# A change to a kernel

A Trainium2 kernel in raw Bass. Each change is traced through the code before it is run; then its result is given, and at the end why.

## The inputs

From the reference program:

~~~python
D_MODEL = 1024
BATCH = 1
SEQ = 512
DEPTH = 1
EPS = 1e-6
N_MOD = 6
CONV_WIDTH = D_MODEL
CONV_KERNEL = 31
MLSTM_HEADS = 4
MLSTM_HEAD_DIM = D_MODEL // MLSTM_HEADS
MLSTM_WIDTH = MLSTM_HEADS * MLSTM_HEAD_DIM
QK_CONV = 4
CHUNK = 64
D_FF = ((8 * D_MODEL + 3 * 256 - 1) // (3 * 256)) * 256
N_GLU = 2 * CONV_WIDTH
N_QK = 2 * MLSTM_WIDTH
N_V = MLSTM_WIDTH
N_O = MLSTM_WIDTH
N_IF = 2 * MLSTM_HEADS
N_MERGE = 2 * D_MODEL
N_IN = N_GLU + N_QK + N_V + N_O + N_IF + N_MERGE
IN_SPLITS = (N_GLU, N_GLU + N_QK, N_GLU + N_QK + N_V, N_GLU + N_QK + N_V + N_O,
             N_GLU + N_QK + N_V + N_O + N_IF)
F_BIAS_OFFSET = N_GLU + N_QK + N_V + N_O + MLSTM_HEADS
DEPTH_2 = 2
N_MIXERS = 3
BLOCK = 128
ROPE_THETA = 500000.0
ROPE_FRAC = 4
NEG_INF = -1e30
A_HEADS = 8
A_QK_DIM = 128
A_ROPE_DIM = A_QK_DIM // ROPE_FRAC
A_NOPE_DIM = A_QK_DIM - A_ROPE_DIM
A_V_DIM = 128
A_KV_RANK = 256
IDX_HEADS = 16
IDX_DIM = 64
TOPK_MAX = 256
B_HEADS = 16
B_KV_HEADS = 4
B_WINDOW = 128
def setup_inputs(seed=0):
    out = dict(first_inputs(seed))
    for name, value in second_inputs(seed + 1).items():
        if name != "x":
            out[name + "_2"] = value
    return out
def setup_inputs(seed=0):
    import zlib
    import numpy as np
    out = dict(_drawn_inputs(seed))
    spreads = {}
    factors = {'conv_dw_b': 5.385,
     'conv_ln_b': 8.0,
     'b_conv_pw': 5.262,
     'qk_conv_b': 8.0,
     'mlstm_norm_g': 3.018,
     'g_mem_2': 8.0,
     'g_final_2': 8.7,
     'a_kv_norm_2': 8.0,
     'b_sinks_2': 30.759,
     'f_conv_b_2': 17.639,
     'g_ffn_2': 8.0}
    for name, (base, spread) in spreads.items():
        noise = np.random.default_rng([zlib.crc32(name.encode()), seed]).standard_normal(out[name].shape)
        drawn = base * np.exp(spread * noise) if base else spread * noise
        out[name] = __import__('jax').numpy.asarray(drawn.astype(out[name].dtype))
    for name, factor in factors.items():
        out[name] = (out[name] * factor).astype(out[name].dtype)
    return out
~~~

## The kernel

This version passes the check below. Parts that the changes do not touch are left out, as marked.

~~~python
from contextlib import ExitStack
import concourse.bass as bass
import concourse.mybir as mybir
import numpy as np
F32 = mybir.dt.float32
F32R = mybir.dt.float32r
I32 = mybir.dt.int32
ACT = mybir.ActivationFunctionType
ALU = mybir.AluOpType
AX = mybir.AxisListType.X
P = 128
T = 512
TB = T // P
D = 1024
DT = D // P
HEADS = 4
KW = 31
QW = 4
FF = 2816
FT = FF // P
# ... lines 21 to 23 left out
IDX_HEADS = 16
TOPK = 128
B_HEADS = 16
EPS = 1e-6
NEG = -1e30
OUTSIDE = -3.0e38
# ... lines 30 to 35 stand in the diff
STAGES = [
    ("glu", 8), ("qk", 8), ("gates", 1), ("v", 4), ("o", 4),
    ("merge_mlstm", 4), ("merge_conv", 4), ("conv_pw", 4), ("mix_out", 4),
    ("a_mem", 2), *ffn_stages(0), ("a_idx", 4), ("a_keys", 1), ("a_kv", 1), ("a_qmem", 1), ("a_q", 4), ("a_uk", 1), ("a_uv", 1),
    ("a_out", 8), *ffn_stages(1),
    ("b_mem", 2), ("b_q", 4), ("b_k", 1), ("b_v", 1), ("b_qmem", 1), ("b_out", 8), *ffn_stages(2),
]
NO_SLOT = {"a_mem", "b_mem"}
PIECES = {"a_mem": 0, "b_mem": 0, "a_keys": 4, "a_uk": 2, "gates": 2, **{f"ffn{k}_up{half}": 2 for k in range(3) for half in range(2)}}
SPLIT = {"a_out", "b_out", "glu", "qk", "a_q", "a_idx", "a_keys", "a_kv", "a_qmem", "b_q", "b_k", "b_v", "b_qmem", "gates", "v", "o", "merge_mlstm", "merge_conv", "conv_pw", "mix_out"} | {name for k in range(3) for name, _ in ffn_stages(k)}
def job_table():
    first, loaded, split, before, n, count = {}, {}, [], [], 0, [0, 0]
    for name, jobs in STAGES:
        first[name] = n
        for j in range(jobs):
            count[n % 2] += 16 * PIECES.get(name, 1)
            loaded[n] = count[n % 2]
            before.append(sum(split[n % 2::2]))
            split.append(name in SPLIT)
            n += 1
    return first, loaded, split, before
# ... lines 57 to 68 left out
COLUMNS = [("b_ada", 48), ("c", 8), ("norm_mix_g", 8), ("b_glu", 16), ("b_qk", 16), ("b_o", 8), ("b_merge", 16),
           ("dw_w", DT * KW), ("dw_b", 8), ("ln_g", 8), ("ln_b", 8), ("b_pw", 8), ("qk_w", 16 * QW), ("qk_b", 16),
           ("mlstm_g", 8), ("norm_ffn_g", 8), ("final_g", 8), ("g_mix", 16), ("g_ffn", 16), ("g_mem", 8),
           ("g_last", 8), ("kv_g", 2), ("fconv_w", 2 * FT * 3), ("fconv_b", 2 * FT), ("sinks", B_HEADS),
           ("b_if", 1)]
COL, NCOL = {}, 0
# ... lines 75 to 86 left out
def constants():
# ... lines 88 to 90 left out
    for name, half, heads in (("rot32", 16, 1), ("rot64", 8, 2)):
# ... lines 92 to 115 left out
    for name, rot, period in (("inv32", 32, P), ("inv64", 16, 64)):
        inv = np.float32(500000.0) ** (-np.arange(0, rot, 2, dtype=np.float32) / np.float32(rot))
        col = np.zeros((P, 1), np.float32)
# ... lines 119 to 151 left out
def build(nc, io):
    ctx = ExitStack()
    with ctx:
# ... lines 155 to 159 left out
        xT = sb("xT", [P, DT, T])
# ... lines 161 to 166 left out
        rstd = sb("rstd", [P, T])
        square = sb("square", [P, 2, T])
# ... lines 169 to 230 left out
        hid = [split_region("hid_hi", HALVES[0][1], T)]
# ... lines 232 to 235 left out
        RING = 4
# ... lines 237 to 264 left out
        banks = [ctx.enter_context(nc.psum_tensor(f"bank{i}", [P, T], F32)) for i in range(8)]
# ... lines 266 to 274 left out
        S = {n: sem(n) for n in (
            "start_ready mix_square0 mix_square1 rows_inverse rows_spread half_upper half_lower rows_ready "
            "mem_square mem_ready x_in ada_rows_done ada_rows_copied ada_first_done ada_begun ada_summed ada_copied ada_cols_done "
            "gates_zero gate_cum gate_ready cols_in cons_in consts_in pos_in vbias_in vbias_sums mem_in out_written pads_zero silu_c_ready modg_ready angle_ready "
            "square_ready square_used root_ready norm_ready norm_scaled norm_hi hid_hi_ready hid_ready sig_ready qk_raw conv4_begun conv4_ready conv_begun conv_taken "
            "softplus_ready g_turned decay_ready g_cols_ready nm_ready em_ready "
# ... lines 281 to 287 left out
        def col(name, i):
            return cols[:, COL[name] + i:COL[name] + i + 1]
# ... lines 290 to 295 left out
        def con(name, n=P, p=P):
            return cons[0:p, CON[name]:CON[name] + n]
# ... lines 298 to 300 left out
        SIZE = {name: (OUT_K * P if name in ("a_out", "b_out") else DT * 2 * P) for name in SPLIT}
# ... lines 302 to 327 left out
        TILES_BEFORE, NORM_NO = {}, {}
# ... lines 329 to 349 left out
        def norm_root(act, name):
            tiles, w = NORM_TILES[name]
            act.wait_ge(S["square_used"], TILES_BEFORE[name] + tiles)
            if TILES_BEFORE[name]:
                act.wait_ge(S["norm_ready"], TILES_BEFORE[name])
            out = root(name)[:, 0:w]
            nc.scalar.activation(out, banks[4][:, 0:w], ACT.Sqrt, bias=con("eps", 1)).then_inc(S["root_ready"], 1)
# ... lines 357 to 370 left out
        def late_upper(act, norm, name, j):
            n = LATE_TILES[norm] + j
            act.wait_ge(S["resid_ready"], n + 1)
            nc.scalar.activation(h_split[0][:, j, :], banks[2 * one(name, j)[0]][:], ACT.Identity,
                                 scale=late_gain(norm, j)).then_inc(S["late_hi"], 1)
# ... lines 376 to 393 left out
        def late_dve(dve, steps, norm, name, gate=None):
# ... lines 395 to 443 left out
            mean = con("mean_d") if tiles == DT else con("mean_r")
# ... lines 445 to 450 left out
                                 stop=(c == tiles - 1)).then_inc(S["square_used"], 1)
        def norm_dve(dve, steps, name, src, dst, gain, shift=None):
            tiles, w = NORM_TILES[name]
            dve.wait_ge(S["root_ready"], NORM_NO[name] + 1)
            inv = root(name)[:, 0:w]
            steps.did(nc.vector.reciprocal(inv, inv))
            steps.settle()
            for c in range(tiles):
                ins = nc.vector.scalar_tensor_tensor(out=dst[:, c, 0:w], in0=src[:, c, 0:w], scalar=gain(c),
                                                     in1=inv, op0=ALU.mult, op1=ALU.mult)
                if shift is not None:
                    steps.did(ins)
                    steps.settle()
                    ins = nc.vector.tensor_scalar(dst[:, c, 0:w], dst[:, c, 0:w], shift(c), None, ALU.add)
                ins.then_inc(S["norm_ready"], 1)
# ... lines 466 to 469 left out
        def norm_dve_split(dve, steps, name, src, gain, shift=None):
# ... lines 471 to 479 left out
            def lower(c):
# ... lines 481 to 489 left out
                ins.then_inc(S["norm_ready"], 1)
# ... lines 491 to 495 left out
        def a_groups():
            for hd in range(A_HEADS):
                for b in range(TB):
                    n = (b + 1) * P
                    mask = con("causal_bias") if b == 0 else chosen_at(b)
                    yield dict(b=b, n=n, scores=[(n, tile(hd)[:, b * P:(b + 1) * P], k_heads[:, hd, 0:n])], mask=mask,
                               scale=P ** -0.5, heads=[(0, n)], out=[part[:, hd, :] for part in out_split["a_out"]],
# ... lines 503 to 534 left out
        def _(sp):
            w_in = io["w_in"].rearrange("(c p) n -> p c n", p=P)
            sp.dma_start(cols[:], io["columns"]).then_inc(S["cols_in"], 16)
            sp.dma_start(cons[:, 0:EARLY_CONSTS], io["constants"][:, 0:EARLY_CONSTS]).then_inc(S["cons_in"], 16)
            def fetch(name, kc, width, pieces, i, u, p):
                for lo, hi, src in pieces:
                    sp.dma_start(slot(p, kc, width)[:, :, lo:hi], src[:, :, 2 * i + u, :]).then_inc(weights_in[p], 16)
            def load(name, kc, width, pieces, also=None):
# ... lines 543 to 551 left out
                for i, u, p, use in pairs(sp, name, first):
                    if split:
                        sp.wait_ge(lo_ready[p], SPLITS_BEFORE[n0 + u] + i)
                    else:
                        sp.wait_ge(product_done[p], use)
# ... lines 557 to 559 left out
            def slot_free(n):
                p = n % 2
                before = slot_before(n)
                if JOB_SPLIT[before]:
                    sp.wait_ge(lo_ready[p], SPLITS_BEFORE[n])
                else:
                    sp.wait_ge(product_done[p], before // 2 + 1)
            def cut(w, lo, hi, n):
                return w[:, :, lo:hi].rearrange("p c (j n) -> p c j n", n=n)
            def load_one(name, j, kc, width, pieces):
                p, use = one(name, j)
                slot_free(FIRST[name] + j)
                for lo, hi, src in pieces:
                    sp.dma_start(slot(p, kc, width)[:, :, lo:hi], src).then_inc(weights_in[p], 16)
# ... lines 574 to 580 left out
            def load_glu(j):
# ... lines 582 to 584 left out
                sp.dma_start(slot(p, 1, DT * 2 * P)[:, 0, :], io["w_glu"][j]).then_inc(weights_in[p], 16)
            for half in range(2):
                sp.dma_start(xT[:, 4 * half:4 * half + 4, :].rearrange("p a b -> p (a b)"),
                             io["x"][:, 4 * T * half:4 * T * (half + 1)]).then_inc(x_first_in[half], 16)
            load_glu(0)
            for c in range(DT):
                sp.dma_start(ada_first[c], io["w_ada_first"][c]).then_inc(ada_first_in[c], 16)
            load_glu(1)
            sp.dma_start(cons[:, EARLY_CONSTS:], io["constants"][:, EARLY_CONSTS:]).then_inc(S["consts_in"], 16)
# ... lines 594 to 596 left out
            sp.wait_ge(S["gates_zero"], 1)
# ... lines 598 to 603 left out
            sp.wait_ge(S["num_ready"], HEADS)
            sp.wait_ge(S["den_ready"], HEADS)
            sp.dma_start(memT, io["mem"].rearrange("(c p) t -> p c t", p=P)).then_inc(S["mem_in"], 16)
            sp.wait_ge(S["num_ready"], HEADS)
            sp.dma_start(pos_int, io["positions"]).then_inc(S["pos_in"], 16)
            load("conv_pw", DT, 2 * P, [(0, 2 * P, cut(io["w_conv_pw"][0].rearrange("(c p) n -> p c n", p=P), 0, D, 2 * P))])
            load("mix_out", DT, 2 * P, [(0, 2 * P, cut(io["w_out"][0].rearrange("(c p) n -> p c n", p=P), 0, D, 2 * P))])
            def load_mem(k):
                if k:
                    sp.wait_ge(S["hid_ready"], 2 + FT * (k + 1))
                else:
                    sp.wait_ge(S["gated"], DT)
                sp.dma_start(mem_weights[k], io["w_mem_kv_2"][k].rearrange("(c p) n -> p c n", p=P)).then_inc(S["mem_weights_in"], 16)
            load_mem(0)
            load_ffn(0, io["w_ffn_up"][0], io["w_ffn_down"][0])
            w_a = io["a_w_in_2"][0].rearrange("(c p) n -> p c n", p=P)
# ... lines 620 to 632 left out
            sp.wait_ge(S["uk_pad_zero"], 1)
            uk = io["a_w_uk_2"][0].rearrange("(c p) h n -> p c h n", p=P)
            for c in range(2):
                sp.dma_start(slot(p, 2, D).rearrange("p c (h n) -> p c h n", n=P)[:, c, :, 32:P], uk[:, c]).then_inc(weights_in[p], 16)
            load_one("a_uv", 0, 2, D, [(0, D, io["a_w_uv_2"][0].rearrange("(c p) h n -> p c (h n)", p=P))])
            out_of = lambda w: cut(w.rearrange("(c p) n -> p c n", p=P), 0, D, P)
            load("a_out", OUT_K, P, [(0, P, out_of(io["a_w_out_2"][0]))])
            load_ffn(1, io["f_w_up_2"][0], io["f_w_down_2"][0])
            load_mem(1)
            w_b = io["b_w_in_2"][0].rearrange("(c p) n -> p c n", p=P)
            load("b_q", DT, 2 * P, [(0, 2 * P, cut(w_b, 0, D, 2 * P))])
            for name, lo in (("b_k", D), ("b_v", D + 2 * P), ("b_qmem", D + 4 * P)):
# ... lines 645 to 654 stand in the diff
                w = slot(p, kc, width)
                for m in range(tiles):
                    for c in range(kc):
                        last = nc.tensor.matmul(banks[2 * p + m][:], w[:, c, m * P:(m + 1) * P], rhs(c),
                                                start=(c == 0), stop=(c == kc - 1))
                last.then_inc(product_done[p], 1)
# ... lines 661 to 671 left out
            def stage_mean(norm, tiles):
                before, left = TILES_BEFORE[norm], DT - tiles
                pe.wait_ge(S["root_ready"], NORM_NO[norm])
                pe.wait_ge(S["square_used"], before + left)
                nc.tensor.matmul(banks[4][:], con("mean_d"), rstd[:], start=True, stop=False)
                for c in range(left, DT):
                    pe.wait_ge(S["square_ready"], before + c + 1)
                    nc.tensor.matmul(banks[4][:], con("mean_d"), square[:, c % 2, :], start=False,
                                     stop=(c == DT - 1)).then_inc(S["square_used"], 1)
            def late_mean(norm):
                k = LATE_NO[norm]
                pe.wait_ge(S["late_sums"], k + 1)
                if norm == "a_mix":
                    nc.tensor.matmul(banks[6][:], con("mean_d"), square[:, 1, :], start=True, stop=True)
                nc.tensor.matmul(banks[4][:], con("mean_d"), rstd[:], start=True, stop=True).then_inc(S["late_mean"], 1)
            def split_job(p, kc, width, rhs, waits, tiles=2, split=None, between=(), late=None):
                between = list(between)
                w = [(split or w_split)[p][:, part, 0:kc * width].rearrange("p (c n) -> p c n", n=width) for part in range(2)]
# ... lines 690 to 702 left out
            def split_product(name, kc, width, rhs, waits, tiles=2, also=None, norm=None, split=None):
                def turn(i, u, p, use):
                    pe.wait_ge(lo_ready[p], SPLITS_BEFORE[FIRST[name] + u] + i + 1)
                    pe.wait_ge(bank_free[p], use + 1)
                    split_job(p, kc, width, rhs, waits if u == 0 else None, tiles, split)
                    if also:
                        also(i, u, p)
                stage(name, turn, norm, tiles)
# ... lines 711 to 745 left out
            def spread_rows(bank, rows, w):
                for q in range(4):
                    last = nc.tensor.matmul(bank[:, q * w:(q + 1) * w], quarter[:, q * P:(q + 1) * P], rows[:, 0:w], start=True, stop=True)
                return last
# ... lines 750 to 753 left out
            for c in range(DT):
                pe.wait_ge(S[("mix_square0", "mix_square1")[c % 2]], c // 2 + 1)
                for q in range(4):
                    last = nc.tensor.matmul(banks[4][32 * q:32 * q + 32, 0:P], con("mean_d")[:, 32 * q:32 * q + 32], square[:, c % 2, q * P:(q + 1) * P],
                                            start=(c == 0), stop=(c == DT - 1))
                last.then_inc(S["square_used"], 1)
# ... lines 760 to 792 left out
            def first_part(c, m):
                if m == 0:
                    pe.wait_ge(S["norm_ready"], c + 1)
# ... lines 796 to 800 left out
            for c in range(DT + 2):
                if c < DT:
                    shift_scale(c)
                if c == 0:
                    pe.wait_ge(S["pads_zero"], 1)
                    pe.wait_ge(S["rows_inverse"], 1)
                    spread_rows(banks[5], rstd, P).then_inc(S["rows_spread"], 1)
# ... lines 808 to 930 left out
            quarter_sums(banks[4], con("mean_d"), conv, DT, P).then_inc(S["row_sums"], 1)
            def mean_spread():
                pe.wait_ge(S["rows_ready"], 1)
                spread_rows(banks[4], square[:, 0, :], P).then_inc(S["rows_spread"], 1)
            def inverse_spread():
                pe.wait_ge(S["rows_inverse"], 2)
                spread_rows(banks[6], square[:, 1, :], P).then_inc(S["rows_spread"], 1)
            later = lambda: None
            split_job(start_next("merge_conv", 1), DT, 2 * P, h_parts, None, between=[mean_spread] + [later] * 7)
            def squared_deviation(c):
                pe.wait_ge(S["ln_square"], c + 1)
                return xT[:, c, :]
            quarter_sums(banks[5], con("mean_d"), squared_deviation, DT, P).then_inc(S["row_sums"], 1)
            split_job(start_next("merge_conv", 2), DT, 2 * P, h_parts, None, between=[later] * 3 + [inverse_spread] + [later] * 4)
            split_job(start_next("merge_conv", 3), DT, 2 * P, h_parts, None)
            for j in range(4):
                split_job(start_next("conv_pw", j), DT, 2 * P, lambda c, part: conv_split[part][:, c, :], ("conv_lo_ready", 0) if j == 0 else None)
                if j == 1:
                    pe.wait_ge(S["mem_square"], 1)
                    quarter_sums(banks[5], con("mean_d"), lambda c: mem_squares[:, c * MEM:(c + 1) * MEM], DT, MEM // 4).then_inc(S["row_sums"], 1)
                if j == 2:
                    pe.wait_ge(S["rows_inverse"], 3)
                    spread_rows(banks[6], square[:, 0, :], MEM // 4).then_inc(S["rows_spread"], 1)
# ... lines 954 to 968 left out
            split_product("mix_out", DT, 2 * P, lambda c, part: mixed_split[part][:, c, :], ("mixed_lo_ready", 0))
            memory_kv("a_mem", 0, lambda: stage_mean("ffn0", 2))
            def ffn(k):
                for half, (t0, n) in enumerate(HALVES):
                    name = f"ffn{k}_up{half}"
                    if half or k == 0:
# ... lines 975 to 982 stand in the diff
                    if n >= 2:
                        pe.wait_ge(S["rot_sin_ready"], n - 1)
                    nc.tensor.matmul(banks[4 + n % 2][0:rows, :], con(name, rows, rows), tile(t)[0:rows, :],
                                     start=True, stop=True).then_inc(S["rot_ready"], 1)
                return [lambda n=done + k, t=t: step(n, t) for k, t in enumerate(tiles)]
            def rotate(tiles, name, rows, done):
                for step in rotations(tiles, name, rows, done):
                    step()
            def attend(k):
# ... lines 992 to 998 left out
                def turn(g):
# ... lines 1000 to 1003 left out
                    for j, at in enumerate(blocks):
                        last = nc.tensor.transpose(banks[6 + (g0 + g) % 2][:, j * P:(j + 1) * P], probs[:, (g0 + g) % RING, at:at + P],
                                                   con("ident"))
# ... lines 1007 to 1053 left out
            pe.wait_ge(S["root_ready"], NORM_NO["kv"] + 1)
# ... lines 1055 to 1082 left out
            ffn(1)
# ... lines 1084 to 1087 left out
            for b in range(TB):
                last = nc.tensor.matmul(banks[4][:, b:b + 1], rstd[0:1, b * P:(b + 1) * P], con("one", 1, 1), start=True, stop=True)
# ... lines 1090 to 1095 left out
            w = [w_split[p][:, part, :].rearrange("p (c n) -> p c n", n=2 * P) for part in range(2)]
# ... lines 1097 to 1107 left out
            for kv in range(4):
                pe.wait_ge(S["rope_ready"], 26 + kv // 2 + 1)
                if kv >= 2:
                    pe.wait_ge(S["dup_ready"], kv - 1)
                nc.tensor.matmul(banks[6 + kv % 2][:], con("dup_hi" if kv % 2 else "dup_lo"), tile(KEYS[kv // 2]),
                                 start=True, stop=True).then_inc(S["dup_made"], 1)
            pe.wait_ge(S["dup_ready"], 4)
            pe.wait_ge(S["rope_ready"], 28)
            attend(2)
# ... lines 1117 to 1122 stand in the diff
            for p in range(2):
                act.sem_inc(bank_free[p], 1)
            act.sem_inc(S["hid_ready"], 2)
            act.wait_ge(S["cols_in"], 16)
            nc.scalar.activation(silu_c[:], cols[:, COL["c"]:COL["c"] + DT], ACT.Silu).then_inc(S["silu_c_ready"], 1)
            act.sem_inc(S["square_ready"], DT)
            act.wait_ge(S["cons_in"], 16)
            nc.scalar.activation(small[:, 112:113], con("eps", 1), ACT.Sqrt)
            for c in range(0, DT, 2):
                if c % 4 == 0:
                    act.wait_ge(x_first_in[c // 4], 16)
                if c >= 2:
                    act.wait_ge(S["square_used"], c - 1)
                nc.scalar.activation(square[:, 0, :], xT[:, c, :], ACT.Square).then_inc(S["mix_square0"], 1)
            act.wait_ge(S["square_used"], DT)
            nc.scalar.activation(rstd[:, 0:P], banks[4][:, 0:P], ACT.Sqrt, bias=con("eps", 1)).then_inc(S["root_ready"], 1)
            act.dma_start(v_bias, io["v_bias"]).then_inc(S["vbias_in"], 16)
            def split_job(n):
# ... lines 1141 to 1144 left out
                nc.scalar.activation(split_of(JOB_STAGE[n], p)[:, 0, 0:size], slot(p, 1, size)[:, 0, :], ACT.Copy).then_inc(hi_ready[p], 1)
# ... lines 1146 to 1152 left out
            def split_ahead(name, take=None, last_first=False):
                turns = JOBS[name] // 2
                for i, u, p, use in pairs(act, name, 0, turns - 1):
                    if name in SPLIT:
# ... lines 1157 to 1159 left out
                        nc.scalar.activation(split_of(name, p)[:, 0, 0:size], slot(p, 1, size)[:, 0, :], ACT.Copy).then_inc(hi_ready[p], 1)
# ... lines 1161 to 1172 left out
            def squares(norm, tiles=1):
                nc.scalar.activation(small[:, 112 + NORM_NO[norm]:113 + NORM_NO[norm]], con("eps", 1), ACT.Sqrt)
                def take(i, u, p, use):
                    act.wait_ge(bank_free[p], use + 2)
                    for m in range(tiles):
                        n = i * (2 * tiles) + (TILES_BEFORE[norm] + u * tiles + m)
                        act.wait_ge(S["square_used"], n - 1)
                        nc.scalar.activation(square[:, (u * tiles + m) % 2, :], xT[:, i * (2 * tiles) + (u * tiles + m), :],
                                             ACT.Square).then_inc(S["square_ready"], 1)
# ... lines 1182 to 1185 left out
            def take_rows(c):
# ... lines 1187 to 1189 left out
                nc.scalar.activation(ada_rows[:, c % 2, :], banks[3][:, 0:2 * P], ACT.Copy).then_inc(S["ada_rows_copied"], 1)
# ... lines 1191 to 1195 left out
            def split_halves(name, j):
# ... lines 1197 to 1201 left out
                for lo, ready in ((0, S["half_upper"]), (size // 2, hi_ready[p])):
                    nc.scalar.activation(w_split[p][:, 0, lo:lo + size // 2], slot(p, 1, size)[:, 0, lo:lo + size // 2], ACT.Copy).then_inc(ready, 1)
# ... lines 1204 to 1207 left out
            for hd in range(HEADS):
                nc.scalar.activation(ada_sums[:, 0:2 * P], v_bias[:, hd * 2 * P:(hd + 1) * 2 * P], ACT.Copy,
                                     scale=-1.0 / (2 * P), accum_out=small[:, 80 + hd:81 + hd]).then_inc(S["vbias_sums"], 1)
                act.wait_ge(S["vbias_sums"], hd + 1)
            def begin_ada(k):
# ... lines 1213 to 1215 left out
                nc.scalar.activation(banks[6][:], ada_ring[k % 2][:, 0, :], ACT.Copy, scale=silu_c[:, 0:1]).then_inc(S["ada_begun"], 1)
            def take_ada(k):
# ... lines 1218 to 1220 left out
                nc.scalar.activation(ada_sums, banks[6][:], ACT.Copy).then_inc(S["ada_copied"], 1)
# ... lines 1222 to 1226 left out
            def begin_conv(pair):
                for c in (2 * pair, 2 * pair + 1):
# ... lines 1229 to 1232 left out
                    nc.scalar.activation(banks[4 + c % 2][:], conv(c), ACT.Identity, bias=col("dw_b", c),
                                         scale=dw_w[:, c, KW - 1:KW]).then_inc(S["conv_begun"], 1)
            def take_conv(pair):
                for c in (2 * pair, 2 * pair + 1):
                    act.wait_ge(S["conv_ready"], c + 1)
                    nc.scalar.activation(conv(c), banks[4 + c % 2][:], ACT.Copy).then_inc(S["conv_taken"], 1)
# ... lines 1239 to 1253 left out
            for j in range(8):
                p = started("glu", j)
                nc.scalar.activation(sig[:, p, :], banks[2 * p + 1][:], ACT.Sigmoid, bias=col("b_glu", 8 + j)).then_inc(S["sig_ready"], 1)
# ... lines 1257 to 1262 left out
            for j in range(8):
                p = started("qk", j)
                for m in range(2):
                    t = 2 * j + m
                    nc.scalar.activation(qk[:, t, QW - 1:], banks[2 * p + m][:], ACT.Identity, bias=col("b_qk", t)).then_inc(S["qk_raw"], 1)
                for m in range(2):
                    t = 2 * j + m
                    act.wait_ge(S["qk_raw"], t + 1)
                    nc.scalar.activation(banks[2 * p + m][:], banks[2 * p + m][:], ACT.Identity, bias=qk_bb[:, t:t + 1],
                                         scale=qk_w[:, t, QW - 1:QW]).then_inc(S["conv4_begun"], 1)
# ... lines 1273 to 1284 left out
            last = nc.scalar.activation(logf, banks[2 * p][32:32 + HEADS, :], ACT.Identity,
                                        bias=cols[32:32 + HEADS, COL["b_if"]:COL["b_if"] + 1])
# ... lines 1287 to 1292 left out
            nc.scalar.activation(soft, soft, ACT.Ln, bias=1.0).then_inc(S["softplus_ready"], 1)
            for j in range(4):
# ... lines 1295 to 1301 left out
                for b in range(TB):
                    nc.scalar.activation(o_gate[:, b, 0:2 * P], banks[2 * p + b // 2][:, (b % 2) * 2 * P:(b % 2 + 1) * 2 * P],
                                         ACT.Copy, scale=-1.0 / (2 * P), accum_out=small[:, 64 + TB * j + b:65 + TB * j + b]).then_inc(S["v_sums_ready"], 1)
                if j == 2:
                    act.wait_ge(S["nm_ready"], 2)
                    nc.scalar.activation(em_row, em_row, ACT.Exp, scale=2.0).then_inc(S["em_ready"], 1)
                    act.wait_ge(S["g_turned"], 1)
                    nc.scalar.activation(small[:, 0:TB * HEADS], banks[7][:, 0:TB * HEADS], ACT.Copy).then_inc(S["g_cols_ready"], 1)
            split_job(slot_after(FIRST["v"] + 3))
            act.wait_ge(S["v_sums_ready"], TB * HEADS)
            def take_tile(k):
# ... lines 1313 to 1318 left out
                if name == "o":
                    nc.scalar.activation(o_gate[:, k, :], banks[m][:], ACT.Sigmoid, bias=col("b_o", k)).then_inc(S["tile_free"], 1)
                    if m:
                        act.sem_inc(bank_free[p], 1)
                else:
                    nc.scalar.activation(banks[m][:], banks[m][:], ACT.Sigmoid, bias=col("b_merge", k)).then_inc(S["gate_sig"], 1)
                if m:
                    split_job(FIRST[name] + j + 2)
            def take_head(hd):
                act.wait_ge(S["num_ready"], hd + 1)
                for e in range(2):
                    nc.scalar.activation(qk[:, 2 * hd + e, QW - 1:], banks[2 + e][:], ACT.Copy).then_inc(S["num_taken"], 1)
                    if hd:
                        act.wait_ge(S["var_ready"], hd)
                    nc.scalar.activation(square[:, e, :], banks[2 + e][:], ACT.Square).then_inc(S["dev_square"], 1)
# ... lines 1334 to 1336 left out
            def head_root(hd):
                act.wait_ge(S["var_used"], hd + 1)
                nc.scalar.activation(rstd[:], rstd[:], ACT.Sqrt).then_inc(S["head_root"], 1)
# ... lines 1340 to 1357 left out
            nc.scalar.activation(square[:, 0, 0:P], banks[4][:, 0:P], ACT.Copy).then_inc(S["rows_ready"], 1)
            for c in range(DT):
# ... lines 1360 to 1365 left out
                nc.scalar.activation(xT[:, c, :], conv(c), ACT.Square).then_inc(S["ln_square"], 1)
# ... lines 1367 to 1373 left out
            nc.scalar.activation(square[:, 1, 0:P], banks[5][:, 0:P], ACT.Sqrt, bias=con("eps", 1)).then_inc(S["rows_ready"], 1)
            def activated(c):
                act.wait_ge(S["ln_scaled"], c + 1)
                nc.scalar.activation(conv(c), conv(c), ACT.Silu, bias=col("ln_b", c)).then_inc(S["ln_ready"], 1)
            def conv_upper(c):
                act.wait_ge(S["ln_ready"], c + 1)
                nc.scalar.activation(conv_split[0][:, c, :], conv(c), ACT.Copy).then_inc(S["conv_hi_ready"], 1)
# ... lines 1381 to 1387 left out
            def mixed_upper(j):
                p = started("conv_pw", j)
                for m in range(2):
                    act.wait_ge(S["mixed_ready"], 2 * j + m + 1)
                    nc.scalar.activation(mixed_split[0][:, 2 * j + m, :], banks[2 * p + m][:], ACT.Copy).then_inc(S["mixed_hi_ready"], 1)
            mixed_upper(0)
            act.wait_ge(S["mem_in"], 16)
            act.wait_ge(S["y_ready"], DT)
# ... lines 1396 to 1398 left out
            nc.scalar.activation(square[:, 0, 0:MEM // 4], banks[5][:, 0:MEM // 4], ACT.Sqrt, bias=con("eps", 1)).then_inc(S["rows_ready"], 1)
# ... lines 1400 to 1404 left out
            act.dma_start(xT[:].rearrange("p a b -> p (a b)"), io["x"]).then_inc(S["x_in"], 16)
            for m in range(2):
                act.wait_ge(S["mixed_ready"], 7 + m)
                nc.scalar.activation(mixed_split[0][:, 6 + m, :], banks[2 * p + m][:], ACT.Copy).then_inc(S["mixed_hi_ready"], 1)
            act.wait_ge(S["x_in"], 16)
            def ffn(k):
                for half, (t0, tiles) in enumerate(HALVES):
                    def take(i, u, p, use):
                        n = FT * k + t0 + 2 * i + u
                        act.wait_ge(product_done[p], use + 1)
                        gates = banks[2 * p][:]
                        if k:
                            act.wait_ge(S["gates_scaled"], n - FT + 1)
                            w3, b3 = conv3_of(k, t0, tiles)
                            nc.scalar.activation(up_acc[:, p, :], gates, ACT.Identity, bias=b3[:, 2 * i + u, :],
                                                 scale=w3[:, 2 * i + u, 2:3]).then_inc(S["conv3_in"], 1)
                            act.wait_ge(S["conv3_ready"], n - FT + 1)
                            gates = up_acc[:, p, :]
                        nc.scalar.activation(up_gate[:, p, :], gates, ACT.Silu).then_inc(S["act_gate"], 1)
                        act.wait_ge(S["hid_made"], n + 1)
                        nc.scalar.activation(hid[0][:, 0:tiles, :][:, 2 * i + u, :], banks[2 * p][:], ACT.Copy).then_inc(S["hid_hi_ready"], 1)
                    split_ahead(f"ffn{k}_up{half}", take)
                    if half == 0:
# ... lines 1428 to 1434 stand in the diff
                for j in range(DT):
                    n = slot_after(FIRST[name] + j)
                    if j < DT - 1:
                        split_job(n)
                        if j == 0:
                            nc.scalar.activation(small[:, 118 + LATE_NO[norm]:119 + LATE_NO[norm]], con("eps", 1), ACT.Sqrt)
# ... lines 1441 to 1448 left out
            def out_of_job(name, j, parts):
                p, use = one(name, j)
                act.wait_ge(product_done[p], use + 1)
                for dst, m, r, w in parts:
                    last = nc.scalar.activation(dst, banks[2 * p + m][0:r, 0:w], ACT.Copy)
                last.then_inc(bank_free[p], 1)
            split_ahead("mix_out", squares("ffn0", 2), True)
            norm_root(act, "ffn0")
# ... lines 1457 to 1459 left out
            ffn(0)
            def take_tiles(dst):
                def take(i, u, p, use):
                    act.wait_ge(product_done[p], use + 1)
                    for m in range(2):
                        last = nc.scalar.activation(dst[:, 4 * i + 2 * u + m, :], banks[2 * p + m][:], ACT.Copy)
                    last.then_inc(bank_free[p], 1)
                return take
            def attend(k):
                g0, groups = GROUPS_BEFORE[k], ATTENTION[k]
                def exps(g):
# ... lines 1471 to 1474 left out
                    for e, (lo, w) in enumerate(heads):
                        part = probs[:, n % RING, lo:lo + w + with_sink]
                        last = nc.scalar.activation(part, part, ACT.Exp, bias=stat(n, 2 + e), accum_out=stat(n, 4 + e))
                    last.then_inc(S["at_exp"], 1)
                def copies(g):
# ... lines 1480 to 1484 left out
                    nc.scalar.activation(probs_turned[:, n % 3, 0:w], banks[6 + n % 2][:, 0:w], ACT.Copy).then_inc(S["at_copied"], 1)
                def outputs(g):
                    n = g0 + g
                    act.wait_ge(S["at_sums"], n + 1)
                    nc.scalar.activation(groups[g]["out"][0], banks[n // TB % 2][:], ACT.Copy).then_inc(S["at_out"], 1)
# ... lines 1490 to 1497 left out
            nc.scalar.activation(banks[6][:], banks[6][:], ACT.Sqrt).then_inc(S["mix_sqrt"], 1)
# ... lines 1499 to 1503 left out
            nc.scalar.activation(small[:, 0:TB * IDX_HEADS], banks[6][:, 0:TB * IDX_HEADS], ACT.Copy,
                                 scale=(IDX_HEADS * 64) ** -0.5).then_inc(S["w_idx_ready"], 1)
# ... lines 1506 to 1519 left out
            for hd in range(A_HEADS):
# ... lines 1521 to 1524 left out
                nc.scalar.activation(k_heads[:, hd, :], banks[(2 * p, 2 * p + 1, 6, 7)[hd % 4]][:],
                                     ACT.Copy).then_inc(S["k_taken"] if hd < A_HEADS - 1 else bank_free[p], 1)
            p, use = one("a_uv", 0)
            for n in range(2 * TB):
# ... lines 1529 to 1533 left out
                nc.scalar.activation(v_heads[:, b, half * T:(half + 1) * T], banks[2 * p + n % 2][:],
                                     ACT.Copy).then_inc(S["v_taken"] if n < 2 * TB - 1 else bank_free[p], 1)
# ... lines 1536 to 1547 left out
            nc.scalar.activation(small[:, 104:104 + TB], banks[4][:, 0:TB], ACT.Copy).then_inc(S["late_cols_taken"], 1)
# ... lines 1549 to 1552 left out
            for b in range(TB):
                last = nc.scalar.activation(v_groups[:, b, :], banks[2 * p + b // 2][:, (b % 2) * 2 * P:(b % 2 + 1) * 2 * P], ACT.Copy,
                                            scale=small[:, 104 + b:105 + b])
            last.then_inc(bank_free[p], 1)
            for kv in range(4):
                act.wait_ge(S["dup_made"], kv + 1)
                nc.scalar.activation(kw_heads[:, kv, :], banks[6 + kv % 2][:], ACT.Copy).then_inc(S["dup_ready"], 1)
# ... lines 1560 to 1567 left out
        def _(dve):
            steps = Steps(dve, dve_steps)
            nc.vector.memset(rstd[:], 1.0).then_inc(S["start_ready"], 1)
# ... lines 1571 to 1583 left out
            for c in range(1, DT, 2):
                if c % 4 == 1:
                    dve.wait_ge(x_first_in[c // 4], 16)
                if c >= 2:
                    dve.wait_ge(S["square_used"], c - 1)
# ... lines 1589 to 1647 left out
            for hd in range(HEADS):
                part = v_bias[:, hd * 2 * P:(hd + 1) * 2 * P]
# ... lines 1650 to 1739 left out
                nc.vector.scalar_tensor_tensor(out=rstd[:], in0=den, scalar=con("eps", 1), in1=banks[3 if hd < HEADS - 1 else 7][:],
                                               op0=ALU.mult, op1=ALU.add).then_inc(S["var_used"], 1)
# ... lines 1742 to 1830 left out
                    nc.vector.tensor_tensor(out, out, qk[:, t, QW - 1:], ALU.add).then_inc(S["mixed_ready"], 1)
# ... lines 1832 to 1936 left out
            def attend(k):
# ... lines 1938 to 1951 left out
                        ins = nc.vector.tensor_tensor_reduce(out=out, in0=src, in1=mask, scale=grp["scale"], scalar=NEG, op0=op, op1=ALU.max,
                                                             accum_out=stat(n, e))
# ... lines 1954 to 1969 left out
                def weights(g):
                    n = g0 + g
                    steps.settle()
                    for e, (lo, w) in enumerate(groups[g]["heads"]):
                        part = probs[:, n % RING, lo:lo + w]
# ... lines 1975 to 1992 left out
            def ffn(k):
                for half, (t0, tiles) in enumerate(HALVES):
                    w3, _ = conv3_of(k, t0, tiles)
                    for i, u, p, use in pairs(dve, f"ffn{k}_up{half}"):
# ... lines 1997 to 2001 left out
                        nc.vector.tensor_tensor(banks[2 * p][:], banks[2 * p][:], rstd[:], ALU.mult).then_inc(S["gates_scaled"], 1)
                        nc.vector.tensor_tensor(banks[2 * p + 1][:], banks[2 * p + 1][:], rstd[:], ALU.mult).then_inc(S["ups_scaled"], 1)
                        dve.wait_ge(S["conv3_in"], n - FT + 1)
                        dve.wait_ge(S["gates_scaled"], n - FT + 1)
# ... lines 2006 to 2011 left out
                        dve.wait_ge(S["ups_scaled"], n - FT + 1)
# ... lines 2013 to 2024 left out
            def turned_tables(first, done, n):
                dve.wait_ge(S["rot_cos_ready"], done)
                dve.wait_ge(S["rot_sin_ready"], done)
                for k in (first, first + 1):
                    nc.vector.tensor_tensor(trig[:, k, :], trig[:, k, :], rstd[:], ALU.mult).then_inc(S["q_tables"], 1)
# ... lines 2030 to 2048 left out
            for b in range(1, TB):
                if b == TB - 1:
                    norm_dve(dve, steps, "kv", kv_low, kv_low, lambda c: col("kv_g", c))
# ... lines 2052 to 2054 left out
                steps.did(nc.vector.tensor_tensor(diagonal, diagonal, con("causal"), ALU.mult))
                steps.settle()
                steps.did(nc.vector.tensor_tensor(diagonal, diagonal, con("after_fill"), ALU.add))
# ... lines 2058 to 2071 left out
            ffn(1)
            late_root_dve(dve, steps, "b_mix")
            turned_tables(2, 18, 1)
            rope(range(8), 2, P, 18)
            rope(KEYS, 2, P, 26)
            scaled_job("b_qmem", 0, [(q_mem[:, m, :], m, P) for m in range(2)])
            attend(2)
            attend(3)
# ... lines 2080 to 2087 stand in the diff
            def lower_weights(name, p, before):
                size, part = SIZE[name], split_of(name, p)
                pool.wait_ge(hi_ready[p], before + 1)
                nc.gpsimd.tensor_tensor(part[:, 1, 0:size], slot(p, 1, size)[:, 0, :], part[:, 0, 0:size].bitcast(F32),
                                        ALU.subtract).then_inc(lo_ready[p], 1)
            def split_weights(*names, first=0):
# ... lines 2094 to 2103 left out
            def ffn(k):
# ... lines 2105 to 2147 left out
            def gated(hd):
                for t in (2 * hd, 2 * hd + 1):
                    pool.wait_ge(S["hm_ready"], t + 1)
                    nc.gpsimd.tensor_tensor(qk[:, t, QW - 1:], qk[:, t, QW - 1:], o_gate[:, t, :], ALU.mult).then_inc(S["y_ready"], 1)
# ... lines 2152 to 2164 left out
            ffn(0)
# ... lines 2166 to 2188 left out
            ffn(1)
            split_weights("b_q", "b_k", "b_v")
            wait_emptied(pool, "b_q")
            pool.wait_ge(S["q_tables"], 4)
            rope(range(8), 2, P, 18)
            split_weights("b_qmem")
            wait_emptied(pool, "b_k")
# ... lines 2196 to 2201 stand in the diff
    a = {k: np.ascontiguousarray(v) for k, v in inputs.items()}
    tiles = lambda v: v.reshape(-1, P).T
    b_in = a["b_in"][0]
    gates0 = 6 * D
    merge0 = gates0 + 2 * HEADS
    four = lambda v: np.pad(v.reshape(HEADS, 1), ((0, P - HEADS), (0, 0)))
    by_tap = lambda w: w.reshape(w.shape[0], -1, P).transpose(2, 1, 0).reshape(P, -1)
    parts = {
# ... lines 2210 to 2214 left out
        "g_mix": tiles(a["g_mix_2"]), "g_ffn": tiles(a["g_ffn_2"]), "g_mem": tiles(a["g_mem_2"]), "g_last": tiles(a["g_final_2"]),
# ... lines 2216 to 2236 left out
    io = {k: nc.dram_tensor(f"in_{k}", v.shape, mybir.dt.from_np(v.dtype), kind="ExternalInput").ap() for k, v in feeds.items()}
    io["out"] = nc.dram_tensor("out", (D, T), F32, kind="ExternalOutput").ap()
# ... lines 2239 to 2241 left out
~~~

## The check

Each version is built for the chip and then run in the instruction-level simulator with its race detector on. The run must end, and the outputs must be finite and agree with the reference within bounds. A version can fail by a data race, a semaphore race, a deadlock, NaN or inf, wrong values, a read of memory that it has not written, or a refusal by the build. The simulator fills memory that was never written with NaN and refuses most reads of bytes that still belong to an earlier tile.

## Change 1, to the kernel above

~~~diff
--- before.py
+++ after.py
@@ -30,6 +30,8 @@
 CHOSEN = -3.2e38
 SLOT = DT * 2 * P
 OUT_K = 10
+LAST_POOL = 2
+SPREADS = 4
 HALVES = ((0, 12), (12, FT - 12))
 def ffn_stages(k):
     return [(f"ffn{k}_{what}{half}", jobs) for half, (_, n) in enumerate(HALVES) for what, jobs in (("up", n), ("down", DT))]
@@ -645,10 +647,10 @@
                 load_one(name, 0, DT, 2 * P, [(0, 2 * P, w_b[:, :, lo:lo + 2 * P])])
             load("b_out", OUT_K, P, [(0, P, out_of(io["b_w_out_2"][0]))])
             load_ffn(2, io["f_w_up_2"][1], io["f_w_down_2"][1])
-            for c in range(0, DT, 2):
-                sp.wait_ge(S["norm_ready"], TILES_BEFORE["last"] + c + 2)
-                sp.dma_start(io["out"].rearrange("(c p) t -> p c t", p=P)[:, c:c + 2, :], xT[:, c:c + 2, :]).then_inc(S["out_written"], 16)
-            sp.wait_ge(S["out_written"], 16 * DT // 2)
+            for c in range(LAST_POOL, DT):
+                sp.wait_ge(S["norm_ready"], TILES_BEFORE["last"] + c - LAST_POOL + 1)
+                sp.dma_start(io["out"].rearrange("(c p) t -> p c t", p=P)[:, c, :], xT[:, c, :]).then_inc(S["out_written"], 16)
+            sp.wait_ge(S["out_written"], 16 * DT)
         @block.tensor
         def _(pe):
             def job(p, kc, width, rhs, tiles):
@@ -975,8 +977,7 @@
                         split_product(name, DT, 2 * P, h_parts, None if half else ("norm_ready", TILES_BEFORE["ffn0"]))
                     else:
                         late_product(name, f"ffn{k}")
-                    split_product(f"ffn{k}_down{half}", n, P, lambda c, part: hid[part][:, c, :], ("hid_ready", 2 + FT * k + t0), tiles=1,
-                                  norm="last" if half and k == 2 else None)
+                    split_product(f"ffn{k}_down{half}", n, P, lambda c, part: hid[part][:, c, :], ("hid_ready", 2 + FT * k + t0), tiles=1)
             ffn(0)
             def rotations(tiles, name, rows, done):
                 def step(n, t):
@@ -1117,6 +1118,19 @@
             attend(3)
             output("b_out", 4)
             ffn(2)
+            before = TILES_BEFORE["last"]
+            pe.wait_ge(S["square_used"], before + DT - 1)
+            for q in range(4):
+                nc.tensor.matmul(banks[4][32 * q:32 * q + 32, 0:P], con("mean_d")[:, 32 * q:32 * q + 32], rstd[:, q * P:(q + 1) * P],
+                                 start=True, stop=False)
+            pe.wait_ge(S["square_ready"], before + DT)
+            for q in range(4):
+                last = nc.tensor.matmul(banks[4][32 * q:32 * q + 32, 0:P], con("mean_d")[:, 32 * q:32 * q + 32], square[:, (DT - 1) % 2, q * P:(q + 1) * P],
+                                        start=False, stop=True)
+            last.then_inc(S["square_used"], 1)
+            pe.wait_ge(S["rows_inverse"], SPREADS)
+            spread_rows(banks[5], rstd, P).then_inc(S["rows_spread"], 1)
+            spread_rows(banks[6], rstd, P).then_inc(S["rows_spread"], 1)
         @block.scalar
         def _(act):
             steps = Steps(act, act_steps)
@@ -1428,7 +1442,15 @@
                         split_ahead(f"ffn{k}_down{half}")
                 if k == 2:
                     split_ahead("ffn2_down1", squares("last"), True)
-                    norm_root(act, "last")
+                    act.wait_ge(S["square_used"], TILES_BEFORE["last"] + DT)
+                    nc.scalar.activation(rstd[:, 0:P], banks[4][:, 0:P], ACT.Sqrt, bias=con("eps", 1)).then_inc(S["root_ready"], 1)
+                    for c in range(LAST_POOL):
+                        nc.scalar.activation(xT[:, c, :], xT[:, c, :], ACT.Copy, scale=col("g_last", c)).then_inc(S["mixed_ready"], 1)
+                    act.wait_ge(S["rows_spread"], SPREADS + 2)
+                    nc.scalar.activation(square[:, 0, :], banks[6][:], ACT.Copy).then_inc(S["rows_ready"], 1)
+                    for c in range(LAST_POOL):
+                        act.wait_ge(S["y_ready"], DT + c + 1)
+                        act.dma_start(io["out"].rearrange("(c p) t -> p c t", p=P)[:, c, :], xT[:, c, :]).then_inc(S["out_written"], 16)
                 else:
                     late_stage(f"ffn{k}_down1", AFTER_FFN[k])
             def late_stage(name, norm):
@@ -2080,8 +2102,13 @@
             late_dve(dve, steps, "ffn2", "b_out")
             late_root_dve(dve, steps, "ffn2")
             ffn(2)
+            dve.wait_ge(S["root_ready"], NORM_NO["last"] + 1)
+            nc.vector.reciprocal(rstd[:, 0:P], rstd[:, 0:P]).then_inc(S["rows_inverse"], 1)
             wait_emptied(dve, "ffn2_down1")
-            norm_dve(dve, steps, "last", xT, xT, lambda c: col("g_last", c))
+            dve.wait_ge(S["rows_spread"], SPREADS + 1)
+            for c in range(LAST_POOL, DT):
+                nc.vector.scalar_tensor_tensor(out=xT[:, c, :], in0=xT[:, c, :], scalar=col("g_last", c), in1=banks[5][:],
+                                               op0=ALU.mult, op1=ALU.mult).then_inc(S["norm_ready"], 1)
         @block.gpsimd
         def _(pool):
             steps = Steps(pool, pool_steps)
@@ -2196,6 +2223,10 @@
             rope(KEYS, 2, P, 26)
             split_weights("b_out")
             ffn(2)
+            pool.wait_ge(S["rows_ready"], 4)
+            for c in range(LAST_POOL):
+                pool.wait_ge(S["mixed_ready"], DT + c + 1)
+                nc.gpsimd.tensor_tensor(xT[:, c, :], xT[:, c, :], square[:, 0, :], ALU.mult).then_inc(S["y_ready"], 1)
 def kernel(**inputs):
     import concourse.bacc as bacc
     from concourse.bass_utils import run_bass_kernel_spmd
~~~

### Trace

1. Hunks in order.
   - Constants `LAST_POOL = 2` and `SPREADS = 4`.
   - SP: six one-tile output DMAs (c = 2..7) on `norm_ready`; final `out_written` target 128.
   - PE `ffn`: `norm="last"` is dropped from the down product.
   - PE end: quarter-wise mean into bank 4, then spreads into banks 5 and 6 (`square_used`, `square_ready`, `rows_inverse`, `rows_spread`).
   - ACT end: root into `rstd[:, 0:P]`, scaling of xT tiles 0 and 1 (`mixed_ready`), bank 6 copied to `square[:, 0, :]` (`rows_ready`), two output DMAs on `y_ready`.
   - DVE end: reciprocal (`rows_inverse`), six products from bank 5 (`norm_ready`).
   - Pool end: two products (`y_ready`).

2. Does the new PE block still compute the sum that the removed `norm="last"` gave? `stage` is left out, but `stage_mean(norm, tiles)` shows the protocol. With tiles = 1, left = 7: PE waits `square_used` at before+7, multiplies `rstd[:]` as the accumulated squares, then adds `square[:, 7 % 2, :]` with one increment. The new block waits `before + DT - 1`, which is before+7, reads `rstd` in four 128-column pieces, waits `square_ready` at before+8, then adds `square[:, 1, :]`. Terms and the closing count before+8 agree. The engine that adds the seven squares into `rstd` is in left-out lines; the diff leaves it alone.

3. Are four `start=True` matmuls in one bank safe with the accumulation that follows? The piece for q writes partitions 32q..32q+31, columns 0..127. The PSUM page of the Trainium skill says a `first_mm` clears bits over the bank times the quadrants written, so q = 1 does not clear q = 0's bits. The second group with `start=False` then adds in each quadrant. Contraction is 128 rows for all, so only column tiles differ; no pair comes from different row tiles. Shapes: lhsT [128, 32], rhs [128, 128], out [32, 128]. Sound.

4. `stage_mean` also waited on `root_ready` at NORM_NO, and `norm_root` on `norm_ready`; both go. Could bank 4 or `rstd` still be in use? Bank 4's previous shown use is `late_mean` for ffn2, consumed by ACT's `late_root_act(act, "ffn2")`, which `late_root_dve(dve, steps, "ffn2")` waits for before DVE's `ffn(2)`. That `ffn(2)` scales gates by `rstd`, and PE's down products wait on `hid_ready`, which follows the scaled gates. PE reaches the new block only after those, plus before+7 of `square_used`. Ordered through the data chain.

5. ACT root: `act.wait_ge(S["square_used"], TILES_BEFORE["last"] + DT)`. The last increment sits on the last matmul; the TensorE page says matmuls complete in program order, so all four reads of `rstd` and all eight writes of bank 4 are over before ACT writes `rstd[:, 0:P]`. Row 32q+i, column j now holds token 128q+j's root. The increment of `root_ready` replaces the one in `norm_root`, so DVE's wait NORM_NO+1 keeps its value.

6. Counts for the reused row semaphores. `rows_inverse`: PE waits 1, 2 and 3 earlier (mix, layer norm, memory), so DVE's reciprocal makes it 4 and `SPREADS` matches. `rows_spread`: increments shown are mix, `mean_spread`, `inverse_spread`, memory = 4; the new ones make 5 and 6. DVE waits 5, ACT waits 6. `rows_ready`: shown increments are the mean copy, the layer-norm root and the memory root = 3; ACT's copy makes 4, Pool waits 4. All three totals fit.

7. `mixed_ready`: the mixing waits go 2j+m+1 up to 6, and ACT's `7 + m` ends at 8. New increments from ACT are 9 and 10; Pool waits `DT + c + 1` = 9, 10. `y_ready`: `gated(hd)` over four heads gives 8, and ACT waits DT. Pool's new increments are 9 and 10; ACT waits 9, 10. Could an old wait be met by a new increment? Those increments depend on the whole ffn2 chain, far behind the old waits. No ambiguity shows.

8. Is there a circular wait at the end? PE mean needs the last square from ACT; ACT root needs PE; DVE reciprocal needs the root and is issued before `wait_emptied`; PE spread needs the reciprocal; ACT's copy needs the second spread; Pool needs that copy and ACT's scaling; ACT's DMA needs Pool. ACT issues scaling, then the copy, then the Pool waits. The chain runs one way.

9. Spread operands: `quarter[:, q*P:(q+1)*P]` [128, 128] against `rstd[:, 0:128]`, into columns q*128 of banks 5 and 6. All 128 rows of `rstd[:, 0:P]` are written. Four `start=True` in one bank are harmless since each column range is written once and nothing accumulates. Is `quarter` still intact this late? Its definition is left out; it was last used at `conv_pw` j = 2. Constants such as `con("ident")` and `con("one", 1, 1)` stay live into later stages, but no printed line says where `quarter` lies. Nothing printed overwrites it; this remains the unseen point.

10. Banks 5 and 6 beforehand: rotations and attention use them, the late norm of ffn2 uses bank 5, and the ffn pairs use banks 2p+m, 0 to 3. Their attention readers feed `b_out`, long before, and bank 5's later reader, `late_root_dve(dve, steps, "ffn2")`, comes before DVE's `ffn(2)`. Afterwards DVE reads bank 5 while PE writes bank 6 and ACT reads bank 6: separate banks, and each reader waits for its own spread. No collision.

11. xT hazards. ACT overwrites tiles 0 and 1 after its own squares of them; the residual writes come before the squares through `bank_free[p]` at use+2. DVE overwrites tiles 2..7 after `rows_spread` 5, which follows `root_ready`, hence all the squares. ACT's tiles and DVE's tiles are disjoint. Pool reads tile c after `mixed_ready` 9+c, and ACT sends it after `y_ready` 9+c.

12. `square[:, 0, :]`: it held tile 6's square, consumed by before+7. ACT writes it after before+8 has been seen, and Pool reads it after `rows_ready` 4. Full 512 columns come from bank 6. Closed by `pool.wait_ge(S["rows_ready"], 4)`.

13. Operand rules. DVE's `scalar_tensor_tensor` has one PSUM tensor, `banks[5][:]`, and SBUF xT with an SBUF scalar: allowed. Pool touches only SBUF. ACT `Copy` with a column scale already appears in `begin_ada`. DMA sources are xT in SBUF, [128, 512] against the matching `out` slice.

14. Output totals: SP waits TILES_BEFORE+1 for c = 2, +4 for c = 5, +6 for c = 7, against six DVE increments. `out_written` gets 6 × 16 from SP and 2 × 16 from ACT = 128 = `16 * DT`, and only the full total is waited on. Every tile 0..7 is sent once. The value is x · g · inverse root either way.

15. Weighing: no counter, bank or buffer order is seen to break. The riskiest new access is the late read of `quarter`, whose storage is not printed; if it were reused, the values would be wrong. Among visible accesses the riskiest is Pool's read of `square[:, 0, :]`, closed by the wait on `rows_ready` 4. The forecast is a pass.

Verdict before the run: it passes the check (chance of passing: 80 in 100).

### Result

The version passed the check. It also gave the right result on a Trainium2 chip.

## Why change 1 passed

A near version failed with a data race:

~~~text
PsumBankConflict: PSUM bank conflict (core 0): Activation READ(bank5) and the earlier DVE READ(bank5) both use PSUM bank 5, partitions 0-31, and nothing orders them: the earlier instruction is DVE instruction #1953 and engine Activation is only synchronized with DVE instructions through #1948.
[cut]
~~~

From that version to this one:

~~~diff
--- before.py
+++ after.py
@@ -31,5 +31,6 @@
 SLOT = DT * 2 * P
 OUT_K = 10
-LAST_POOL = 3
+LAST_POOL = 2
+SPREADS = 4
 HALVES = ((0, 12), (12, FT - 12))
 def ffn_stages(k):
@@ -1128,6 +1129,7 @@
                                         start=False, stop=True)
             last.then_inc(S["square_used"], 1)
-            pe.wait_ge(S["rows_inverse"], 4)
+            pe.wait_ge(S["rows_inverse"], SPREADS)
             spread_rows(banks[5], rstd, P).then_inc(S["rows_spread"], 1)
+            spread_rows(banks[6], rstd, P).then_inc(S["rows_spread"], 1)
         @block.scalar
         def _(act):
@@ -1445,6 +1447,6 @@
                     for c in range(LAST_POOL):
                         nc.scalar.activation(xT[:, c, :], xT[:, c, :], ACT.Copy, scale=col("g_last", c)).then_inc(S["mixed_ready"], 1)
-                    act.wait_ge(S["rows_spread"], 5)
-                    nc.scalar.activation(square[:, 0, :], banks[5][:], ACT.Copy).then_inc(S["rows_ready"], 1)
+                    act.wait_ge(S["rows_spread"], SPREADS + 2)
+                    nc.scalar.activation(square[:, 0, :], banks[6][:], ACT.Copy).then_inc(S["rows_ready"], 1)
                     for c in range(LAST_POOL):
                         act.wait_ge(S["y_ready"], DT + c + 1)
@@ -2104,5 +2106,5 @@
             nc.vector.reciprocal(rstd[:, 0:P], rstd[:, 0:P]).then_inc(S["rows_inverse"], 1)
             wait_emptied(dve, "ffn2_down1")
-            dve.wait_ge(S["rows_spread"], 5)
+            dve.wait_ge(S["rows_spread"], SPREADS + 1)
             for c in range(LAST_POOL, DT):
                 nc.vector.scalar_tensor_tensor(out=xT[:, c, :], in0=xT[:, c, :], scalar=col("g_last", c), in1=banks[5][:],
~~~

The place most easily broken is the inverse root, read by two engines at once. DVE multiplies tiles 2 to 7 with `in1=banks[5][:]`, while ACT copies the same values into `square[:, 0, :]` for Pool, which cannot read PSUM.

In the near version ACT's copy also read `banks[5][:]`, and both engines waited only for `rows_spread` 5. Each was ordered behind PE, but neither behind the other. The message names exactly that: an Activation read and an earlier DVE read of bank 5, partitions 0-31, with nothing ordering them. That the pair is ACT's `Copy` and one of DVE's `scalar_tensor_tensor` products is likely; the message gives no opcode.

Here `spread_rows(banks[6], rstd, P)` makes a second copy, and ACT waits `SPREADS + 2` = 6 and reads `banks[6][:]`. DVE waits 5 and reads bank 5. No bank is shared between them.

The deciding rule is in the message and in the PSUM page of the Trainium skill: two different engines on one bank and quadrant collide, reads against reads included. On the chip that page reports an error and mostly wrong data; no chip run of the near version is shown. `LAST_POOL` going from 3 to 2 only moves tile 2's product from ACT and Pool to DVE, and its output DMA from ACT to SP.

The trace in hindsight. The forecast was right. Step 10 decided it: "DVE reads bank 5 while PE writes bank 6 and ACT reads bank 6: separate banks". It did not spell out that two reads of one bank would already collide, the very fault of the near version.

Recounted: `rows_spread` 4 before, then 5 and 6; `rows_inverse` 4; `rows_ready` 4; `mixed_ready` and `y_ready` 9 and 10; `out_written` 96 + 32 = 128.

Step 2 rested on left-out lines for the sum in `rstd`, step 4 partly on unprinted chains, and step 9 left the storage of `quarter` open. The right result, in the simulator and on the chip, settles that `quarter` still held its values at the end.

To carry over. When a change lets a second engine read a PSUM result that another engine also reads, check that the two reads are ordered or lie in different banks or quadrants; a shared wait on the producer does not order the readers.
